# A change to a kernel

A Trainium2 kernel in raw Bass. Each change is traced through the code before it is run; then its result is given, and at the end why.

## The inputs

From the reference program:

~~~python
D_MODEL = 1024
BATCH = 1
SEQ = 256
DEPTH = 2
DEC_BATCH = 8
DEC_SEQ = 4
PAST_LEN = 2048
PAGE_SIZE = 128
MIX = D_MODEL
HEAD_DIM = 64
A_W = MIX // 4
B_W = (3 * MIX) // 8
C_W = MIX - A_W - B_W
A_DK = HEAD_DIM
A_DV = HEAD_DIM
A_HEADS = A_W // A_DV
B_BD = HEAD_DIM
B_BLOCKS = B_W // B_BD
C_DK = HEAD_DIM
C_DV = HEAD_DIM
C_HEADS = C_W // C_DV
LRU_C = 8.0
CONV_W = 4
CHUNK = 64
DN_CONV_CH = 2 * C_HEADS * C_DK + C_W
IN_SPLITS = (A_HEADS * A_DK, A_HEADS * A_DK, A_W, A_W, B_W, B_W,
             C_HEADS * C_DK, C_HEADS * C_DK, C_W, C_W, C_HEADS, C_HEADS)
N_IN = sum(IN_SPLITS)
PEER_HEADS = 8
PEER_DQ = 128
PEER_NKEYS = 128
PEER_TOPK = 16
PEER_N = PEER_NKEYS * PEER_NKEYS
PEER_BLOCK = 256
EPS = 1e-6
kernel_name = 'hymba_hgrn2_rglru_gdn_peer_step'
~~~

The reference program's inputs, by name, type and shape:

~~~text
x_prompt: float32 [1, 256, 1024]
x_sample: float32 [8, 4, 1024]
state_hgrn: float32 [2, 8, 4, 64, 64]
state_lru_h: float32 [2, 8, 384]
state_lru_conv: float32 [2, 8, 3, 384]
state_dn: float32 [2, 8, 6, 64, 64]
state_dn_conv: float32 [2, 8, 3, 1152]
c_prompt: float32 [1, 1024]
c_sample: float32 [8, 1024]
w_ada: float32 [2, 1024, 6144]
b_ada: float32 [2, 6144]
norm1_g: float32 [2, 1024]
norm2_g: float32 [2, 1024]
w_in: float32 [2, 1024, 3340]
lb_param: float32 [2, 256]
a_norm_g: float32 [2, 64]
lru_conv_w: float32 [2, 4, 384]
lru_conv_b: float32 [2, 384]
lru_wa: float32 [2, 6, 64, 64]
lru_ba: float32 [2, 384]
lru_wx: float32 [2, 6, 64, 64]
lru_bx: float32 [2, 384]
lru_L: float32 [2, 384]
dn_conv_w: float32 [2, 4, 1152]
dn_A_log: float32 [2, 6]
dn_dt_bias: float32 [2, 6]
dn_norm_g: float32 [2, 64]
w_out: float32 [2, 1024, 1024]
peer_wq: float32 [2, 1024, 1024]
peer_k1: float32 [2, 128, 64]
peer_k2: float32 [2, 128, 64]
peer_u: float32 [2, 16384, 1024]
peer_v: float32 [2, 16384, 1024]
final_norm_g: float32 [1024]
~~~

## The kernel

This version passes the check below. Parts that the changes do not touch are left out, as marked.

~~~python
from contextlib import ExitStack, contextmanager
import concourse.bass as bass
from concourse import mybir
F32 = mybir.dt.float32
BF16 = mybir.dt.bfloat16
F32R = mybir.dt.float32r
U32 = mybir.dt.uint32
ALU = mybir.AluOpType
ACT = mybir.ActivationFunctionType
AX = mybir.AxisListType.X
ds = bass.ds
P = 128
D = 1024
KD = D // P
DEPTH = 2
# ... lines 16 to 25 left out
HEADS, NKEYS, TOPK = 8, 128, 16
RING = 3
PARTS = 3
# ... lines 29 to 36 left out
XRING = 4
HC = 8
COND = 32
T_BETA = 0
# ... lines 41 to 47 left out
T_U = T_QUERY + KD
T_V = T_U + NKEYS
# ... lines 50 to 89 left out
SLOTS = HEADS * TOPK // FOLD
SPOTS = 32
# ... lines 92 to 104 left out
class Chain:
    def __init__(self, eng, sem, base=0):
        self.eng, self.sem, self.base, self.n = eng, sem, base, 0
    def __call__(self, ins):
        self.n += 1
        ins.then_inc(self.sem, 1)
        self.eng.wait_ge(self.sem, self.base + self.n)
# ... lines 112 to 120 left out
def hold(eng, sem, value, spare):
    eng.wait_ge(sem, value)
    eng.sem_inc(spare, 1)
# ... lines 124 to 146 left out
def clear(nc, sems):
    numbers = sorted(s.num for s in sems)
    first = 0
    for n in range(1, len(numbers) + 1):
        if n == len(numbers) or numbers[n] != numbers[n - 1] + 1:
            nc.sync.sem_clear(range(numbers[first], numbers[n - 1] + 1))
            first = n
@contextmanager
def signals(nc, m, names):
    ctx = ExitStack()
    m.stage += 1
    sems = {n: ctx.enter_context(nc.semaphore(f"{n}_of_{m.stage}")) for n in names.split()}
    clear_retired(nc, m)
    yield sems
    m.retired.append((ctx, sems))
def clear_retired(nc, m):
    for ctx, sems in m.retired:
        clear(nc, sems.values())
        ctx.close()
    m.retired.clear()
class Memory:
    def __init__(self, nc, ctx):
        self.retired, self.stage = [], 0
        def sb(name, shape, dtype=F32):
            return ctx.enter_context(nc.sbuf_tensor(name, shape, dtype))
        self.x = sb("x_res", [P, KD, NT])
        self.ring = sb("ring", [P, RING, D])
        parts_at = -(-nc.sbuf_base // 32) * 32
        self.parts = sb("parts", [P, PARTS, 2, D // 2], F32R)
# ... lines 176 to 189 left out
        self.first_bias = self.keep[:, 3 * P + 1:3 * P + 1 + 2 * KD]
# ... lines 191 to 193 left out
        self.loaded = [ctx.enter_context(nc.semaphore(f"tile_loaded{i}")) for i in range(RING)]
        self.fetched = [ctx.enter_context(nc.semaphore(f"row_fetched{i}")) for i in range(ROWS)]
        self.done = [ctx.enter_context(nc.semaphore(f"tile_done{i}")) for i in range(RING)]
        self.xloaded = [ctx.enter_context(nc.semaphore(f"extra_loaded{i}")) for i in range(XRING)]
        self.xdone = [ctx.enter_context(nc.semaphore(f"extra_done{i}")) for i in range(XRING)]
# ... lines 199 to 266 left out
    def wait_tile(self, eng, n):
        eng.wait_ge(self.loaded[n % RING], 16 * (n // RING + 1))
    def wait_done(self, eng, n):
        eng.wait_ge(self.done[n % RING], n // RING + 1)
def load_tiles(eng, m, stream, l, first, end):
    for n in range(first, end):
        if n >= RING:
            m.wait_done(eng, n - RING)
        eng.dma_start(m.ring[:, n % RING, :], stream[l, n, :, :]).then_inc(m.loaded[n % RING], 16)
def load_many(eng, m, stream, l, first, end):
    turns = (end - first) // RING
    with eng.Fori(0, turns) as g:
        for j in range(RING):
            n = first + j
            eng.wait_ge(m.done[n % RING], g + n // RING)
            eng.dma_start(m.ring[:, n % RING, :], stream[l, g * RING + n, :, :]).then_inc(m.loaded[n % RING], 16)
# ... lines 283 to 313 left out
    return pe.matmul(out, m.ones, m.square[:, k, :], start=(k == 0), stop=(k == KD - 1))
def root_of_mean(act, m, sums):
    return act.activation(m.rms[:, :], sums, ACT.Sqrt, bias=m.eps, scale=1.0 / D)
def part(m, q, side):
# ... lines 318 to 323 stand in the diff
        eng.wait_ge(m.loaded[t % RING], g * 16 + 16 * (t // RING + 1))
    eng.wait_ge(s["parts_used"], g * 2 * RING + (q + 1))
    eng.activation(m.parts[:, q % PARTS, 0, :], half_tile(m, t, half), ACT.Copy).then_inc(s["hi_ready"], 1)
def split_low(eng, m, s, first, g, j, half):
    t, q = first + j, 2 * j + half
    eng.wait_ge(s["hi_ready"], g * 2 * RING + (q + 1))
    eng.tensor_tensor(m.parts[:, q % PARTS, 1, :], half_tile(m, t, half), m.parts[:, q % PARTS, 0, :].bitcast(F32),
                      ALU.subtract).then_inc(m.done[t % RING] if half else s["lo_ready"], 1)
def wait_low(eng, m, s, first, g, j, half):
    t = first + j
    if half:
        eng.wait_ge(m.done[t % RING], g + (t // RING + 1))
    else:
        eng.wait_ge(s["lo_ready"], g * RING + (j + 1))
def each_tile(eng, first, end, body, ring=RING):
    assert first % ring == 0
    start, turns = first // ring, end // ring
    if turns - start == 1:
        for j in range(ring):
# ... lines 343 to 349 left out
def split_product(pe, m, s, first, g, j, hr, out, tokens, columns=None):
    for half in range(2):
        hi, lo = part(m, 2 * j + half, 0), part(m, 2 * j + half, 1)
        pe.wait_ge(s["hi_ready"], g * 2 * RING + (2 * j + half + 1))
# ... lines 354 to 363 left out
        mm.then_inc(s["parts_used"], 1)
# ... lines 365 to 367 left out
def ada_index(i):
    if i >= MODS_T:
        return T_NEXT + i - MODS_T
    return T_X + i // 2 if i % 2 else ring_tile(i)
def load_extra(eng, m, extra, stream, l, e):
    if e >= XRING:
        eng.wait_ge(m.xdone[e % XRING], e // XRING)
    eng.dma_start(extra[:, e % XRING, :], stream[l, T_X + e, :, :]).then_inc(m.xloaded[e % XRING], 16)
def ada_tile(pe, m, extra, i, ps):
    if i % 2:
        e = i // 2
        pe.wait_ge(m.xloaded[e % XRING], 16 * (e // XRING + 1))
        ada_product(pe, m, i % KD, extra[:, e % XRING, :], ps).then_inc(m.xdone[e % XRING], 1)
    else:
        t = ring_tile(i)
        m.wait_tile(pe, t)
        ada_product(pe, m, i % KD, m.ring[:, t % RING, :], ps).then_inc(m.done[t % RING], 1)
# ... lines 385 to 391 left out
    for half in range(2):
# ... lines 393 to 398 left out
def copy_rows(act, m, s, rows, ps, n):
    e = (KD * n + KD - 1) // 2
    act.wait_ge(m.xdone[e % XRING], e // XRING + 1)
    act.activation(rows, ps[:, 0:2 * P], ACT.Copy).then_inc(s["rows_out"], 1)
def copy_columns(act, m, s, ps, n, done):
    act.wait_ge(s["cols_ready"], done)
    dst, src = ada_columns(m, SECTIONS[n], ps)
    act.activation(dst, src, ACT.Copy).then_inc(s["cols_out"], 1)
def add_bias(link, m, first, end, bias):
    link(link.eng.tensor_tensor(m.mod[:, first:end, :], m.mod[:, first:end, :], spread(bias, 2, 1 + NB), ALU.add))
def norm_gain(link, m, which, norm=None):
# ... lines 410 to 423 stand in the diff
        def _(sp):
# ... lines 425 to 435 stand in the diff
            for k in range(KD):
                square_column(act, m, k, s["squares_ready"])
            act.wait_ge(s["sums_ready"], 1)
            act.wait_ge(s["keep_loaded"], 16)
            root_of_mean(act, m, ps_sum[:, 0:NT]).then_inc(s["root_ready"], 1)
            act.wait_ge(s["cond_loaded"], 16)
            act.activation(m.cond[:, :, :], m.cond[:, :, :], ACT.Silu).then_inc(s["cond_ready"], 1)
# ... lines 443 to 452 stand in the diff
            for k in range(KD):
                pe.wait_ge(s["squares_ready"], k + 1)
                mm = sum_column(pe, m, k, ps_sum[:, 0:NT])
            mm.then_inc(s["sums_ready"], 1)
            pe.wait_ge(s["cond_ready"], 1)
# ... lines 458 to 468 stand in the diff
        def _(v):
# ... lines 470 to 478 stand in the diff
def kinds(d):
    return (False, True) if d < NS else (False,)
def length(sample):
# ... lines 482 to 490 left out
def project_block(nc, m, l, hr, stream, small_in, mixc_in, state_in):
    names = ("small_loaded mixc_loaded states_loaded "
             "scaled samples_scaled samples_hi samples_lo step chain z_out tok_turned tok_out pads_ready hi_ready lo_ready "
             "lb_ready lb_out f_ready gate_copied pool_step parts_used h_hi h_lo conv_step conv_done soft_in soft_exp qkv_ready")
    SILU_AT = len(Z_ORDER) - len(SILU_Z)
    tok_rows = m.square[0:2 * C_HEADS, 0, :]
    shift, gain = m.mod[:, 0:KD, :], m.gain[:, 0, :, :]
    with signals(nc, m, names) as s, nc.psum_tensor("ps_z", [P, 4, 512], F32) as ps_z, \
# ... lines 499 to 505 stand in the diff
                s["states_loaded"], 16)
            load_many(sp, m, stream, l, RING, T_LOCAL0 + RING)
            sp.wait_ge(s["mixc_loaded"], 16)
            sp.wait_ge(s["states_loaded"], 16)
# ... lines 510 to 515 stand in the diff
            high(0)
# ... lines 517 to 529 stand in the diff
                act.wait_ge(s["tok_turned"], 1)
                act.activation(m.tok[:, 0:2, :], tok_ps[:, 0:4 * C_HEADS].rearrange("p (t c) -> p t c", t=2), ACT.Copy)
                act.wait_ge(s["pads_ready"], 4)
                act.activation(m.tok[0:32, 2, :], tok_ps[0:32, 4 * C_HEADS:6 * C_HEADS], ACT.Copy).then_inc(s["tok_out"], 1)
# ... lines 534 to 543 left out
            for t in range(1 + IN_TILES):
                for q in range(PARTS + 2 * t, min(PARTS + 2 * t + 2, 2 * (1 + IN_TILES))):
                    split_high(act, m, s, T_BETA, 0, q // 2, q % 2)
                if t == 0:
                    act.wait_ge(s["parts_used"], 2 + PARTS)
# ... lines 549 to 555 left out
                act.wait_ge(s["parts_used"], 2 * (t + 1) + PARTS)
                src = ps_z[:, t % 4, 0:NT]
                if z in CONV_Z:
                    ext = m.xb[:, z - 8, :] if z < 14 else m.xc[:, z - 14, :]
                    act.activation(ext[:, CONV - 1:XP], src[:, 0:NP], ACT.Copy)
                    act.activation(ext[:, XP:XW].rearrange("p (b s) -> p b s", b=NB)[:, :, CONV - 1:],
                                   src[:, NP:NT].rearrange("p (b s) -> p b s", b=NB), ACT.Copy).then_inc(s["z_out"], 1)
                else:
                    f = ACT.Silu if z in SILU_Z else ACT.Sigmoid if z in SIGM_Z else ACT.Gelu_apprx_tanh if z in GELU_Z else ACT.Copy
                    slot = z if z < 8 else z - 3 if z < 14 else z - 12
                    act.activation(m.zact[:, slot, :], src, f).then_inc(s["z_out"], 1)
# ... lines 567 to 579 left out
        def _(pool):
# ... lines 581 to 592 left out
            pool.tensor_tensor(lb, m.par("lb")[:, A_PAIRS:2 * A_PAIRS], m.par("lb")[:, 0:A_PAIRS], ALU.subtract).then_inc(
# ... lines 594 to 601 left out
            pool.sem_inc(s["f_ready"], 1)
# ... lines 603 to 623 left out
        def _(v):
            steps = Steps(v, s["step"])
            def scaled(k):
                v.scalar_tensor_tensor(m.h[:, k, 0:NP], m.x[:, k, 0:NP], gain[:, k, 0:1], m.rms[:, 0:NP],
                                       ALU.mult, ALU.mult).then_inc(s["scaled"], 1)
            def low(k):
# ... lines 630 to 635 stand in the diff
            steps.wait(normed)
            gained = steps(v.tensor_tensor(batched(hs), batched(hs), spread(gain[:, :, 1:], 3, NS), ALU.mult))
            scaled(1)
            steps.wait(gained)
# ... lines 640 to 643 left out
            low(1)
            v.wait_ge(s["samples_hi"], 1)
            v.tensor_tensor(hr[:, 1, :, NP:NT], hs, hr[:, 0, :, NP:NT].bitcast(F32), ALU.subtract).then_inc(s["samples_lo"], 1)
            for k in range(2, KD):
# ... lines 648 to 656 stand in the diff
                for t in tiles:
                    src, tap = ext[:, t, k:k + YW], w[:, 4 * t + k:4 * t + k + 1]
                    if k:
                        v.wait_ge(s["conv_step"], count[0] - len(tiles) + 1)
# ... lines 661 to 694 left out
            for t in range(1, 1 + IN_TILES):
# ... lines 696 to 702 left out
                if 0 <= n - CONV_AT < 4 * CONV:
# ... lines 704 to 709 left out
                    if k == CONV - 1:
                        v.wait_ge(s["conv_step"], count[0])
                        v.sem_inc(s["conv_done"], 1)
# ... lines 713 to 724 left out
                elif n == IN_TILES - 6:
                    v.wait_ge(s["f_ready"], 1)
                    link(v.tensor_copy(m.start0[:, :, :], m.hgate[1]))
                    v.sem_inc(s["gate_copied"], 1)
# ... lines 729 to 735 left out
        def _(pe):
            def turn_tokens():
                pe.wait_ge(s["z_out"], 1)
                for t in range(3):
                    n = min(P, NT - t * P)
# ... lines 741 to 747 stand in the diff
                    pe.wait_ge(s["z_out"], t - 3)
                if t == 2:
                    turn_tokens()
                split_product(pe, m, s, T_BETA, 0, t, hr, ps_z[:, t % 4, 0:NT], NT, s["h_lo"] if t == 0 else None)
def keep_busy(pe, m, out, n):
    operand = m.keep[:, 0:2 * P].bitcast(BF16)
    for _ in range(n):
        pe.matmul(out, operand[:, 0:P], operand, start=True, stop=True)
def local_block(nc, m, l, extra, stream, ps_mod):
    names = ("qt_ready gate_ps a_spread step gates_out a_ready root_in root_ready "
             "qk_sums qk_root qk_inverse qk_spread resets_ready outs_ready rows_out "
             "cols_ready cols_out")
    with signals(nc, m, names) as s, nc.psum_tensor("ps_q", [P, 7, 512], F32) as ps, nc.Block() as block:
# ... lines 761 to 787 left out
        def _(pe):
            def ada(first, end):
                for i in range(first, end):
                    if i >= KD and i % KD == 0:
                        pe.wait_ge(s["cols_out"], i // KD)
                    ada_tile(pe, m, extra, i, ps_mod)
            def turn(n):
                pe.wait_ge(s["rows_out"], n + 1)
                ada_turn(pe, m, ps_mod, rows).then_inc(s["cols_ready"], 1)
# ... lines 797 to 804 left out
            pe.sem_inc(m.done[T_GATE % RING], 1)
# ... lines 806 to 819 left out
        def _(act):
# ... lines 821 to 836 left out
            act.activation(th[:, :, :], th[:, :, :], ACT.Sqrt, scale=-1.0).then_inc(s["root_ready"], 1)
# ... lines 838 to 860 left out
        def _(v):
# ... lines 862 to 869 left out
            v.wait_ge(s["root_ready"], 1)
# ... lines 871 to 884 left out
def hgrn_block(nc, m, l, extra, stream, ps_mod):
# ... lines 886 to 892 left out
    with signals(nc, m, names) as s, nc.psum_tensor("ps_sums", [P, 3, 512], F32) as ps_sums, \
            nc.psum_tensor("ps_outer", [P, 4, 512], F32) as ps_outer, nc.Block() as block:
# ... lines 895 to 897 left out
        after = f.take(A_PAIRS, BLOCKS, HD)
# ... lines 899 to 926 left out
        def _(act):
            for tt in range(3):
# ... lines 929 to 931 left out
                act.activation(vtok[0:n, tt, :], ps_outer[0:n, tt, 2 * P:4 * P], ACT.Copy).then_inc(s["kt_out"], 1)
# ... lines 933 to 965 left out
        def _(pe):
            def distance(d):
# ... lines 968 to 972 left out
                mm.then_inc(s["sums_ready"], 1)
            def ada(first, end):
                for i in range(first, end):
                    if i % KD == 0 and i > LOCAL_ADA:
                        pe.wait_ge(s["cols_out"], (i - LOCAL_ADA) // KD)
                    ada_tile(pe, m, extra, i, ps_mod)
            def turn(n):
                pe.wait_ge(s["rows_out"], n)
                ada_turn(pe, m, ps_mod, ada_rows).then_inc(s["cols_ready"], 1)
# ... lines 982 to 1000 left out
            def products(step):
                pe.wait_ge(s["vm_ready"], step + 1)
                for pair in range(A_PAIRS):
                    if step >= 2:
                        pe.wait_ge(s[f"after{pair}"], HALF * (step - 1))
# ... lines 1006 to 1059 left out
        def _(ve):
            steps = Steps(ve, s["step"])
            summed = {}
# ... lines 1063 to 1067 left out
            def values(d):
                ve.wait_ge(s["sums_ready"], d + 1)
# ... lines 1070 to 1076 left out
                for k in kinds(d):
                    tmp[k] = compact(prod_s if k else prod_p, k, d)
                    steps.wait(summed[k])
# ... lines 1080 to 1086 left out
            for d in range(2, C):
                pairs(d)
                values(d - 1)
                if d == 2:
                    ve.sem_inc(s["sample_free"], 1)
            values(C - 1)
            steps.wait(steps.n)
            ve.sem_inc(s["values_done"], 1)
# ... lines 1095 to 1120 left out
def delta_block(nc, m, l):
    H, C, G, LEVELS = C_HEADS, HD, 2, 6
# ... lines 1123 to 1128 left out
    with signals(nc, m, names) as s, nc.psum_tensor("ps_delta", [P, 8, 512], F32) as ps, nc.Block() as block:
# ... lines 1130 to 1185 left out
        TURNS = (("k", 0, 6), ("v", 0, 6), ("q", 0, 6), ("k", 1, 7), ("v", 1, 6), ("q", 1, 6))
# ... lines 1187 to 1562 left out
        def _(v):
# ... lines 1564 to 1620 left out
            def scaled_keys(g):
                parts = vn[:, g, :, :].rearrange("p h (n c) -> p n h c", n=2)
# ... lines 1623 to 1627 left out
            def scaled_values(g):
                parts = vn[:, g, :, :].rearrange("p h (n c) -> p n h c", n=2)
# ... lines 1630 to 1635 left out
            def sample_first():
# ... lines 1637 to 1643 left out
                v.sem_inc(s["s_keys"], 1)
            def sample_second():
# ... lines 1646 to 1649 left out
                v.sem_inc(s["s_keys"], 1)
# ... lines 1651 to 1723 left out
            def new_state(c):
                high = slice(C_PAIRS * C, H * C)
# ... lines 1726 to 1746 left out
def output_block(nc, m, l, hr, stream, small_out, state_out):
    names = ("step squares_ready sums_ready root_ready inverse spread spread_read normed out_ready x_ready squares2 sums2 "
             "root2 h_ready h_hi query_ready query_out outs_saved states_saved")
    tiles = (0, 1, 5, 6, 7)
    spread_bank = (5, 6, 7, 4, 5)
    HALF = KD // 2
    with signals(nc, m, names) as s, nc.psum_tensor("ps_w", [P, 8, 512], F32) as ps, nc.Block() as block:
# ... lines 1754 to 1758 left out
        def _(sp):
            load_tiles(sp, m, stream, l, T_OUT + RING, T_QUERY)
            sp.dma_start(small_out[l, :, :], m.outs[:, :]).then_inc(s["outs_saved"], 16)
            sp.dma_start(state_out[l, :, :], m.states.rearrange("p a b c -> p (a b c)")).then_inc(s["states_saved"], 16)
# ... lines 1763 to 1766 left out
        def _(act):
            act.activation(sq[:, 0:2, :], m.mixed[:, 0:2, :], ACT.Square).then_inc(s["squares_ready"], 1)
            act.activation(sq[:, 2:5, :], m.mixed[:, 5:8, :], ACT.Square).then_inc(s["squares_ready"], 1)
            act.wait_ge(s["sums_ready"], 1)
            act.activation(norm, ps[0:12, 4, 0:NT], ACT.Sqrt, bias=m.eps[0:12, :], scale=1.0 / HD).then_inc(s["root_ready"], 1)
            for k in range(KD):
                act.wait_ge(s["x_ready"], 2 * k + 2)
# ... lines 1774 to 1776 left out
            for k in range(KD):
                act.wait_ge(s["h_ready"], 2 * k + 2)
                act.activation(hr[:, 0, k, :], m.h[:, k, 0:NP], ACT.Copy).then_inc(s["h_hi"], 1)
            for i in range(HEADS):
# ... lines 1781 to 1785 left out
                act.activation(m.query[:, h, :], ps[:, h, 0:NT], ACT.Copy).then_inc(s["query_out"], 1)
        @block.vector
        def _(v):
            link = Chain(v, s["step"])
            v.wait_ge(s["root_ready"], 1)
# ... lines 1791 to 1804 left out
            steps = Steps(v, s["step"])
# ... lines 1806 to 1811 left out
            v.wait_ge(s["x_ready"], 2 * KD)
# ... lines 1813 to 1823 left out
        def _(pe):
            def half_product(half, first, end):
                for i in range(first, end):
# ... lines 1827 to 1830 left out
                    if k in tiles:
                        pe.wait_ge(s["normed"], tiles.index(k) + 1)
# ... lines 1833 to 1837 left out
                    if i % 2:
                        mm.then_inc(m.done[t % RING], 1)
            pe.wait_ge(s["squares_ready"], 1)
            for n in range(5):
                if n == 2:
                    pe.wait_ge(s["squares_ready"], 2)
                mm = pe.matmul(ps[0:12, 4, 0:NT], m.mix("head_sum")[:, 12 * n:12 * n + 12], sq[:, n, :],
                               start=(n == 0), stop=(n == 4))
            mm.then_inc(s["sums_ready"], 1)
# ... lines 1847 to 1867 left out
            for k in range(KD):
# ... lines 1869 to 1877 left out
                mm.then_inc(m.done[t % RING], 1)
def experts_block(nc, m, l, hr, stream, spots_in):
# ... lines 1880 to 1885 left out
    with signals(nc, m, names) as s, nc.psum_tensor("ps_s", [P, 4, 512], F32) as ps_s, \
            nc.psum_tensor("ps_u", [P, RING, 512], F32) as ps_u, \
            nc.psum_tensor("ps_pick", [P, 512], F32) as ps_w, nc.Block() as block:
        @block.sync
        def _(sp):
            load_many(sp, m, stream, l, T_U + RING, T_U + SOFT)
            sp.wait_ge(s["found"], 3)
            sp.dma_start(m.spots.bitcast(F32), spots_in).then_inc(s["spots_loaded"], 16)
# ... lines 1894 to 1940 left out
        def _(act):
            act.sem_inc(s["act_out"], RING)
            act.sem_inc(s["parts_used"], PARTS)
            def scores(tt, n):
                act.wait_ge(s["score_ps"], tt + 1)
                act.activation(m.score[:, tt, 4 * n:4 * n + 4, :].rearrange("p a b -> p (a b)"), ps_s[:, n, :], ACT.Copy).then_inc(
                    s["score_out"], 1)
            def gelu(g, j):
                act.wait_ge(s["parts_used"], g * 2 * RING + (2 * (j + 1) + PARTS))
# ... lines 1950 to 1970 left out
            act.activation(m.score[:, 0, 0:4, :].rearrange("p (s n) k -> p s (n k)", s=2), ps_s[:, 0:2, 0:2 * NKEYS],
                           ACT.Copy).then_inc(s["score_out"], 1)
            each_tile(act, SCORES2, TOKENS, tile)
            act.wait_ge(s["tokens_ps"], 1)
            for n in range(2):
                tile(TOKENS // RING, n)
                act.activation(m.tokens[:, n * 512:(n + 1) * 512], ps_s[:, n, :], ACT.Copy).then_inc(s["tokens_out"], 1)
# ... lines 1978 to 1984 left out
            for kind, to in ((1, m.second_key), (2, m.gate_of)):
                act.activation(to, ps_s[:, kind, 0:NP], ACT.Copy).then_inc(s["picks_ready"], 1)
# ... lines 1987 to 1999 left out
        def _(v):
# ... lines 2001 to 2024 left out
            for tt, (heads, slot, sel) in enumerate(GROUPS):
# ... lines 2026 to 2053 left out
                if tt < 2:
                    v.sem_inc(s["found"], 1)
            first, second = GROUPS[2][2][:, 0], GROUPS[2][2][:, 1]
            rows, base = m.total[:, 0:SLOTS], m.par("row_base")
# ... lines 2058 to 2062 left out
            v.sem_inc(s["found"], 1)
            def second_half(g, j):
                v.wait_ge(s["lo_ready"], g * RING + (j + 1))
# ... lines 2066 to 2096 left out
def gates_block(nc, m, l, stream):
    GROUP = 4
    SETS = 4
    STEP = SPOTS // GROUP
    TURNS = NP // SPOTS
    GROUPS = NP // GROUP
    BANKS = 2
# ... lines 2104 to 2108 left out
    with signals(nc, m, names) as s, \
            nc.sbuf_tensor("onehot", [P, 2, SETS, GROUP, P], F32) as onehot, \
            nc.psum_tensor("ps_d", [P, BANKS, GROUP, P], F32) as ps_d, \
            nc.psum_tensor("ps_next", [P, 512], F32) as ps_next, \
            nc.psum_tensor("ps_g", [P, SETS, GROUP, P], F32) as ps_g, nc.Block() as block:
        first, second = onehot[:, 0, :, :, :], onehot[:, 1, :, :, :]
# ... lines 2115 to 2126 left out
        def _(pe):
            pe.sem_inc(s["gate_ps"], SETS)
# ... lines 2129 to 2133 left out
            def gates(q):
                pe.wait_ge(s["weighted"], q + 1)
# ... lines 2136 to 2141 left out
            def modulation(n):
                if n == KD:
                    pe.wait_ge(s["cols_out"], 1)
# ... lines 2145 to 2148 left out
            for q in range(GROUPS):
# ... lines 2150 to 2154 left out
                elif q in MOD_TURNS:
                    n = MOD_TURNS.index(q)
                    pe.wait_ge(s["rows_out"], n + 1)
                    ada_turn(pe, m, ps_next, mod_rows).then_inc(s["cols_ready"], 1)
        @block.gpsimd
        def _(pool):
            with pool.Fori(0, TURNS) as i:
                for g in range(STEP):
                    pool.wait_ge(s["gate_ps"], i * STEP + (g + 1))
                    pool.tensor_tensor(second[:, g % SETS, :, :], spread(m.iota, 1, GROUP),
                                       spread(tokens_of(m.second_key, i, g), 2, P),
                                       ALU.subtract).then_inc(s["distance_ready"], 1)
        @block.scalar
        def _(act):
# ... lines 2169 to 2176 left out
            def next_rows(n):
                last = (n + 1) * KD - 1
                act.wait_ge(s[f"mod_done{last % MOD_RING}"], last // MOD_RING + 1)
                act.activation(mod_rows, ps_next[:, 0:2 * P], ACT.Copy).then_inc(s["rows_out"], 1)
            def next_columns(n):
                act.wait_ge(s["cols_ready"], n + 1)
                dst, src = ada_columns(m, SECTIONS[MODS_T // KD + n], ps_next)
                act.activation(dst, src, ACT.Copy).then_inc(s["cols_out"], 1)
# ... lines 2185 to 2193 left out
        def _(v):
            v.sem_inc(s["first_ready"], SETS)
            v.sem_inc(s["weighted"], SETS)
# ... lines 2197 to 2203 left out
            def weigh(i, g):
                v.wait_ge(s["gate_ps"], i * STEP + (g + 1 + SETS))
                a = m.act[:, :, ds(i * SPOTS + g * GROUP, GROUP)]
                v.tensor_tensor(a, a, ps_g[:, g % SETS, :, :].rearrange("p t e -> p e t"), ALU.mult).then_inc(s["weighted"], 1)
# ... lines 2208 to 2210 left out
            with v.Fori(0, TURNS - 1) as i:
                for g in range(STEP):
                    onehots(i, g + AHEAD)
                    weigh(i, g)
            for g in range(STEP):
# ... lines 2216 to 2222 stand in the diff
    OPS = SLOTS // ROWS
    DOT = 2
    DOT_END = DOT + OPS
# ... lines 2226 to 2237 stand in the diff
            nc.Block() as block:
        spare = m.sel[:, 0:2, :, :].rearrange("p s t k -> p s (t k)")
        zeros, tmp = spare[:, 0, 0:NP].bitcast(BF16), spare[:, 1, 0:KD * NSAMP].rearrange("p (k t) -> p k t", k=KD)
        def column(g, j):
            return m.act[:, ds(g * VRING + j, 1), :].squeeze(1)
        def slot(j):
            if j < RING:
                n = T_V + j
                return m.ring[:, n % RING, :], m.loaded[n % RING], m.done[n % RING], n // RING
            return more[:, j - RING, :], s[f"loaded{j}"], s[f"done{j}"], 0
        def high(act, g, j, half):
            tile, loaded, _, base = slot(j)
            q = 2 * j + half
            if half == 0:
                act.wait_ge(loaded, g * 16 + 16 * (base + 1))
            act.wait_ge(s["parts_used"], g * 2 * VRING + (q + 1))
            act.activation(m.parts[:, q % PARTS, 0, :], tile[:, half * D // 2:(half + 1) * D // 2], ACT.Copy).then_inc(
                s["hi_ready"], 1)
        def low(v, g, j, half):
            tile, _, done, _ = slot(j)
            q = 2 * j + half
            v.wait_ge(s["hi_ready"], g * 2 * VRING + (q + 1))
            v.tensor_tensor(m.parts[:, q % PARTS, 1, :], tile[:, half * D // 2:(half + 1) * D // 2],
                            m.parts[:, q % PARTS, 0, :].bitcast(F32), ALU.subtract).then_inc(done if half else s["lo_ready"], 1)
        def low_is_there(pe, g, j, half):
            _, _, done, base = slot(j)
            if half:
                pe.wait_ge(done, g + (base + 1))
            else:
                pe.wait_ge(s["lo_ready"], g * VRING + (j + 1))
# ... lines 2268 to 2274 left out
        def _(sp):
            def load(g, j):
                tile, loaded, done, base = slot(j)
                sp.wait_ge(done, g + base)
                sp.dma_start(tile, stream[l, g * VRING + (T_V + j), :, :]).then_inc(loaded, 16)
            for j in range(RING, VRING):
                tile, loaded, _, _ = slot(j)
                sp.dma_start(tile, stream[l, T_V + j, :, :]).then_inc(loaded, 16)
            with sp.Fori(1, TURNS) as g:
                for j in range(VRING):
# ... lines 2285 to 2290 stand in the diff
            for n in range(4):
                pe.matmul(bank(n), zeros[:, 0:P], zeros[:, :], start=True, stop=False)
            def tile(g, j):
                pe.wait_ge(s["act_hi"], g * VRING + (j + 1))
                for half in range(2):
                    q = (2 * j + half) % PARTS
                    hi, lo = part(m, q, 0), part(m, q, 1)
                    pe.wait_ge(s["hi_ready"], g * 2 * VRING + (2 * j + half + 1))
                    for side in range(2):
                        if side and half == 0:
                            pe.wait_ge(s["act_lo"], g * VRING + (j + 1))
# ... lines 2302 to 2308 left out
                    mm.then_inc(s["parts_used"], 1)
            each_tile(pe, 0, VRING * (TURNS - 1), tile, VRING)
            pe.wait_ge(s["samples_ready"], 1)
# ... lines 2312 to 2314 left out
            mm.then_inc(s["samples_summed"], 1)
            each_tile(pe, VRING * (TURNS - 1), NKEYS, tile, VRING)
            for n in range(4):
                pe.matmul(bank(n), zeros[:, 0:P], zeros[:, :], start=False, stop=True).then_inc(s["summed"], 1)
            for k in range(KD):
                pe.wait_ge(s["squares_ready"], k + 1)
                mm = sum_column(pe, m, k, ps_n[:, 0:NT])
            mm.then_inc(s["sums_ready"], 1)
        @block.scalar
        def _(act):
            act.sem_inc(s["parts_used"], PARTS)
            def tile(g, j):
                act.wait_ge(s["parts_used"], g * 2 * VRING + (2 * j + PARTS - 2 * AHEAD + 2))
                act.activation(act_parts[:, j % AHEAD, 0, :], column(g, j), ACT.Copy).then_inc(s["act_hi"], 1)
                for half in range(2):
                    high(act, g, j, half)
            each_tile(act, 0, VRING * DOT_END, tile, VRING)
            act.wait_ge(s["dots_ready"], 1)
            act.activation(m.dot, m.dot, ACT.Gelu_apprx_tanh).then_inc(s["act_ready"], 1)
            each_tile(act, VRING * DOT_END, NKEYS, tile, VRING)
            act.activation(m.rms[:, 0:1], m.eps, ACT.Sqrt).then_inc(s["root_loaded"], 1)
            act.wait_ge(s["root_loaded"], 1)
# ... lines 2337 to 2342 stand in the diff
        def _(pool):
            def tile(g, j):
                pool.wait_ge(s["act_hi"], g * VRING + (j + 1))
                pool.tensor_tensor(act_parts[:, j % AHEAD, 1, :], column(g, j), act_parts[:, j % AHEAD, 0, :].bitcast(F32),
                                   ALU.subtract).then_inc(s["act_lo"], 1)
            v_rows = stream.rearrange("l t p d -> (l t p) d")
            def fetch(table, index, n, i):
                used = n if table is u_rows else OPS + n
# ... lines 2351 to 2355 left out
            for turn in range(TURNS):
                for j in range(VRING):
                    tile(turn, j)
                    for table, index, at in ((u_rows, m.u_row, DOT), (v_rows, m.v_row, ADD)):
# ... lines 2360 to 2362 left out
            each_tile(pool, VRING * TURNS, NKEYS, tile, VRING)
        @block.vector
        def _(v):
            steps = Steps(v, s["step"])
            v.memset(zeros[:, :], 0.0).then_inc(s["zeroed"], 1)
# ... lines 2368 to 2389 left out
            v.sem_inc(s["dots_ready"], 1)
            v.memset(m.tokens, 0.0).then_inc(s["weighted"], 1)
            each_tile(v, VRING * DOT_END, VRING * ADD, tile, VRING)
            v.wait_ge(s["act_ready"], 1)
            v.tensor_tensor(m.dot, m.dot, m.weight, ALU.mult).then_inc(s["weighted"], 1)
            v.wait_ge(s["weighted"], 2)
            each_tile(v, VRING * ADD, VRING * ADD_END, tile_add, VRING)
            v.wait_ge(s[f"row_used{ROWS - 1}"], 2 * OPS)
            v.sem_inc(s["samples_ready"], 1)
            each_tile(v, VRING * ADD_END, VRING * TURNS, tile, VRING)
            v.wait_ge(s["samples_summed"], 1)
            gate = 5 * KD
            gated = steps(v.tensor_tensor(batched(tmp), batched(ps_m[:, 0:KD * NSAMP].rearrange("p (k t) -> p k t", k=KD)),
                                          spread(m.mod[:, gate:gate + KD, 1:], 3, NS), ALU.mult))
            steps.wait(gated)
            v.tensor_tensor(m.x[:, :, NP:NT], m.x[:, :, NP:NT], tmp[:, :, :], ALU.add).then_inc(s["x_ready"], 1)
            scale, shift = m.mod[:, KD:2 * KD, :], m.mod[:, 0:KD, :]
            biased = steps(v.tensor_tensor(scale, scale, spread(m.par("b_ada")[:, KD:2 * KD], 2, 1 + NB), ALU.add))
            v.tensor_tensor(shift, shift, spread(m.par("b_ada")[:, 0:KD], 2, 1 + NB), ALU.add)
            steps.wait(biased)
            v.scalar_tensor_tensor(m.gain[:, 0, :, :], scale, 1.0, spread(m.par("norm1"), 2, 1 + NB), ALU.add, ALU.mult)
            each_tile(v, VRING * TURNS, NKEYS, tile, VRING)
# ... lines 2412 to 2419 stand in the diff
        def _(v):
            for k in range(KD):
                v.scalar_tensor_tensor(m.h[:, k, :], m.x[:, k, :], m.par("final")[:, k:k + 1], m.rms[:, :],
                                       ALU.mult, ALU.mult).then_inc(s["y_ready"], 1)
        @block.sync
        def _(sp):
            for q in range(4):
                k = slice(2 * q, 2 * q + 2)
# ... lines 2428 to 2439 stand in the diff
            with nc.psum_tensor("ps_mod", [P, 512], F32) as ps_mod, \
                    nc.sbuf_tensor("extra_ring", [P, XRING, D], F32) as extra:
                local_block(nc, m, l, extra, stream, ps_mod)
                hgrn_block(nc, m, l, extra, stream, ps_mod)
            delta_block(nc, m, l)
            with nc.sbuf_tensor("h_parts", [P, 2, KD, NP], F32R) as hr:
# ... lines 2446 to 2457 stand in the diff
    f = np.float32
    def cols(w):
        n = w.shape[2] // P
        return w.reshape(DEPTH, KD, P, n, P).transpose(0, 3, 2, 1, 4).reshape(DEPTH, n, P, D)
    stream = np.zeros((DEPTH, TILES, P, D), f)
    for n, section in enumerate(SECTIONS):
        rows = a["w_ada"].reshape(DEPTH, KD, P, 6, D)[:, :, :, section]
        stream[:, [ada_index(KD * n + k) for k in range(KD)]] = np.roll(rows, -1, 0) if section < 2 else rows
    stream[:, T_IN:T_LOCAL0] = cols(a["w_in"][:, :, :IN_TILES * P])[:, Z_ORDER]
    stream[:, T_BETA].reshape(DEPTH, P, KD, P)[:, :, :, :12] = \
        a["w_in"][:, :, IN_TILES * P:].reshape(DEPTH, KD, P, 12).transpose(0, 2, 1, 3)
    gate = stream[:, T_GATE].reshape(DEPTH, P, 8, P)
# ... lines 2470 to 2474 left out
    out = a["w_out"].reshape(DEPTH, KD, P, 2, D // 2)[:, OUT_K].reshape(DEPTH, KD // 2, 2, P, 2, D // 2)
    stream[:, T_OUT:T_QUERY] = out.transpose(0, 4, 1, 3, 2, 5).reshape(DEPTH, KD, P, D)
    stream[:, T_QUERY:T_U] = a["peer_wq"].reshape(DEPTH, KD, P, D)
    stream[:, T_U:T_V] = a["peer_u"].reshape(DEPTH, NKEYS, NKEYS, KD, P).transpose(0, 2, 4, 3, 1).reshape(DEPTH, NKEYS, P, D)
    stream[:, T_V:T_X] = a["peer_v"].reshape(DEPTH, NKEYS, NKEYS, D).transpose(0, 2, 1, 3)
# ... lines 2480 to 2487 left out
    first = np.concatenate([bias[0][:, :2 * KD], feat(a["norm1_g"])[0]], 1)
# ... lines 2489 to 2539 left out
    const("head_sum", heads_of.reshape(P, -1))
    const("head_spread", heads_of.transpose(2, 1, 0).reshape(12, -1))
# ... lines 2542 to 2546 left out
    spots = (spots.reshape(P, -1).view(np.uint32) >> 16).astype(np.uint16).view(f)
    def heads(v, n):
        return v.reshape(DEPTH, NB, n, 2, HD, HD).transpose(0, 3, 4, 2, 1, 5).reshape(DEPTH, P, -1)
    state = np.concatenate([heads(a["state_hgrn"], A_PAIRS), heads(a["state_dn"], C_PAIRS)], 2)
    x = np.concatenate([a["x_prompt"].reshape(NP, D), a["x_sample"].reshape(NB * NS, D)], 0)
    c = np.concatenate([a["c_prompt"], a["c_sample"], np.zeros((COND - 1 - NB, D), f)], 0)
# ... lines 2553 to 2559 stand in the diff
    y = r["y"].transpose(2, 1, 0).reshape(NT, D)
    so = {k: r["small_out"][:, :, a:b] for k, (a, b) in OUTS.items()}
    st = r["state_out"].reshape(DEPTH, 2, HD, A_PAIRS + C_PAIRS, 1 + NB, HD).transpose(0, 4, 3, 1, 2, 5)
    def heads(b0, b1, q0, q1):
        v = st[:, b0:b1, q0:q1]
        return np.ascontiguousarray(v.reshape(DEPTH, b1 - b0, 2 * (q1 - q0), HD, HD))
    def conv(v, n, nb):
        return np.ascontiguousarray(v.reshape(DEPTH, P, n, nb, 3).transpose(0, 3, 4, 2, 1).reshape(DEPTH, nb, 3, n * P))
    def vec(v, nb):
        return np.ascontiguousarray(v.reshape(DEPTH, P, B_TILES, nb).transpose(0, 3, 2, 1).reshape(DEPTH, nb, B_TILES * P))
    ap, cp = A_PAIRS, A_PAIRS + C_PAIRS
    return (np.ascontiguousarray(y[:NP].reshape(1, NP, D)), np.ascontiguousarray(y[NP:].reshape(NB, NS, D)),
# ... lines 2572 to 2585 left out
~~~

## The check

Each version is built for the chip and then run in the instruction-level simulator with its race detector on. The run must end, and the outputs must be finite and agree with the reference within bounds. A version can fail by a data race, a semaphore race, a deadlock, NaN or inf, wrong values, a read of memory that it has not written, or a refusal by the build. The simulator fills memory that was never written with NaN and refuses most reads of bytes that still belong to an earlier tile.

## Change 1, to the kernel above

~~~diff
--- before.py
+++ after.py
@@ -318,6 +318,16 @@
     return m.parts[:, q % PARTS, side, :].rearrange("p (k n) -> p k n", k=KD // 2)
 def half_tile(m, t, half):
     return m.ring[:, t % RING, half * D // 2:(half + 1) * D // 2]
+def first_high(act, m, s):
+    act.wait_ge(s["lead_loaded"], 16)
+    for half in range(2):
+        act.activation(m.parts[:, half, 0, :], half_tile(m, T_BETA, half), ACT.Copy).then_inc(s["lead_hi"], 1)
+def first_low(v, m, s):
+    for half in range(2):
+        v.wait_ge(s["lead_hi"], half + 1)
+        v.tensor_tensor(m.parts[:, half, 1, :], half_tile(m, T_BETA, half), m.parts[:, half, 0, :].bitcast(F32),
+                        ALU.subtract).then_inc(s["lead_lo"], 1)
+    v.wait_ge(s["lead_lo"], 2)
 def split_high(eng, m, s, first, g, j, half):
     t, q = first + j, 2 * j + half
     if half == 0:
@@ -410,14 +420,14 @@
     norm = m.par(("norm1", "norm2")[which]) if norm is None else norm
     scale = m.mod[:, (3 * which + 1) * KD:(3 * which + 2) * KD, :]
     link(link.eng.scalar_tensor_tensor(m.gain[:, which, :, :], scale, 1.0, spread(norm, 2, 1 + NB), ALU.add, ALU.mult))
+ADA_LOADED = " ".join(f"ada_loaded{a}" for a in range(2 * KD))
 def setup_block(nc, m, stream, x_in, c_in, keep_in):
     names = ("cond_loaded keep_loaded x_loaded cond_ready step squares_ready sums_ready root_ready rows_ready rows_out "
-             "cols_ready cols_out")
-    with signals(nc, m, names) as s, signals(nc, m, "ada_loaded0 ada_loaded1 ada_loaded2 ada_loaded3") as loaded, \
+             "cols_ready cols_out lead_loaded lead_hi lead_lo")
+    with signals(nc, m, names) as s, signals(nc, m, ADA_LOADED) as loaded, \
             nc.psum_tensor("ps_first", [P, 2, 512], F32) as ps, nc.psum_tensor("ps_sum", [P, 512], F32) as ps_sum, \
             nc.Block() as block:
         tiles = Area(m.big).take(2 * KD, D)
-        share = KD // 2
         rows = Area(m.big, 2 * KD * D).take(2, 2 * P)
         first = KD * SECTIONS.index(0)
         @block.sync
@@ -425,11 +435,12 @@
             sp.dma_start(m.x[:, :, :], x_in).then_inc(s["x_loaded"], 16)
             sp.dma_start(m.keep[:, :], keep_in).then_inc(s["keep_loaded"], 16)
             sp.dma_start(m.cond[:, :, :], c_in).then_inc(s["cond_loaded"], 16)
-            for g in range(4):
-                for i in range(share):
-                    a = g * share + i
-                    sp.dma_start(tiles[:, a, :], stream[DEPTH - 1, ada_index(first + a), :, :]).then_inc(
-                        loaded[f"ada_loaded{g}"], 16)
+            for a in range(2 * KD):
+                sp.dma_start(tiles[:, a, :], stream[DEPTH - 1, ada_index(first + a), :, :]).then_inc(
+                        loaded[f"ada_loaded{a}"], 16)
+            sp.dma_start(m.ring[:, 0, :], stream[0, 0, :, :]).then_inc(s["lead_loaded"], 16)
+            sp.sem_inc(m.loaded[0], 16)
+            load_tiles(sp, m, stream, 0, 1, RING)
         @block.scalar
         def _(act):
             act.wait_ge(s["x_loaded"], 16)
@@ -443,10 +454,10 @@
             for i in range(2):
                 act.wait_ge(s["rows_ready"], i + 1)
                 act.activation(rows[:, i, :], ps[:, i, 0:2 * P], ACT.Copy).then_inc(s["rows_out"], 1)
-            for i in range(2):
                 act.wait_ge(s["cols_ready"], i + 1)
                 dst, src = ada_columns(m, i, ps[:, i, :])
                 act.activation(dst, src, ACT.Copy).then_inc(s["cols_out"], 1)
+            first_high(act, m, s)
         @block.tensor
         def _(pe):
             pe.wait_ge(s["keep_loaded"], 16)
@@ -458,11 +469,9 @@
             for i in range(2):
                 for k in range(KD):
                     a = i * KD + k
-                    if a % share == 0:
-                        pe.wait_ge(loaded[f"ada_loaded{a // share}"], 16 * share)
+                    pe.wait_ge(loaded[f"ada_loaded{a}"], 16)
                     mm = ada_product(pe, m, k, tiles[:, a, :], ps[:, i, :])
                 mm.then_inc(s["rows_ready"], 1)
-            for i in range(2):
                 pe.wait_ge(s["rows_out"], i + 1)
                 ada_turn(pe, m, ps[:, i, :], rows[:, i, :]).then_inc(s["cols_ready"], 1)
         @block.vector
@@ -470,9 +479,11 @@
             link = Chain(v, s["step"])
             v.wait_ge(s["root_ready"], 1)
             link(v.reciprocal(m.rms[:, :], m.rms[:, :]))
-            v.wait_ge(s["cols_out"], 2)
-            add_bias(link, m, 0, 2 * KD, m.first_bias)
+            for i in range(2):
+                v.wait_ge(s["cols_out"], i + 1)
+                add_bias(link, m, KD * i, KD * (i + 1), m.first_bias[:, KD * i:KD * (i + 1)])
             norm_gain(link, m, 0, m.first_norm)
+            first_low(v, m, s)
 def blocks(x, sample, lo, hi):
     x, c = (x[:, :, NP:NT], NS) if sample else (x[:, :, 0:NP], HC)
     return x.rearrange("p a (n c) -> p a n c", c=c)[:, :, :, lo:hi]
@@ -499,7 +510,6 @@
             nc.psum_tensor("ps_tok", [P, 512], F32) as tok_ps, nc.Block() as block:
         @block.sync
         def _(sp):
-            load_tiles(sp, m, stream, l, 0, RING)
             sp.dma_start(m.small[:, :], small_in[l, :, :]).then_inc(s["small_loaded"], 16)
             sp.dma_start(m.mixc[:, :], mixc_in).then_inc(s["mixc_loaded"], 16)
             sp.dma_start(m.state0[:, :, :, :].rearrange("p a b c -> p (a b c)"), state_in[l, :, :]).then_inc(
@@ -510,6 +520,7 @@
         @block.scalar
         def _(act):
             act.sem_inc(s["parts_used"], PARTS)
+            act.sem_inc(s["hi_ready"], 2)
             def high(k):
                 act.wait_ge(s["scaled"], k + 1)
                 act.activation(hr[:, 0, k, 0:NP], m.h[:, k, 0:NP], ACT.Identity, bias=shift[:, k, 0:1]).then_inc(s["h_hi"], 1)
@@ -517,13 +528,9 @@
             high(1)
             act.wait_ge(s["samples_scaled"], 1)
             act.activation(hr[:, 0, :, NP:NT], m.h[:, :, NP:NT], ACT.Copy).then_inc(s["samples_hi"], 1)
-            high(2)
-            high(3)
-            split_high(act, m, s, T_BETA, 0, 0, 0)
-            for k in range(KD // 2, KD):
+            for k in range(2, KD):
                 high(k)
-            for q in range(1, PARTS):
-                split_high(act, m, s, T_BETA, 0, q // 2, q % 2)
+            split_high(act, m, s, T_BETA, 0, 1, 0)
             def token_rows():
                 act.activation(tok_rows, ps_z[0:2 * C_HEADS, 0, 0:NT], ACT.Copy).then_inc(s["z_out"], 1)
             def tokens():
@@ -630,6 +637,8 @@
                 v.wait_ge(s["h_hi"], k + 1)
                 v.scalar_tensor_tensor(hr[:, 1, k, 0:NP], m.h[:, k, 0:NP], shift[:, k, 0:1],
                                        hr[:, 0, k, 0:NP].bitcast(F32), ALU.add, ALU.subtract).then_inc(s["h_lo"], 1)
+            v.sem_inc(s["lo_ready"], 1)
+            v.sem_inc(m.done[T_BETA % RING], 1)
             hs = m.h[:, :, NP:NT]
             normed = steps(v.tensor_tensor(hs, m.x[:, :, NP:NT], spread(m.rms[:, NP:NT], 1, KD), ALU.mult))
             scaled(0)
@@ -648,9 +657,6 @@
                 if k + 2 < KD:
                     scaled(k + 2)
                 low(k)
-                if k == KD // 2 - 1:
-                    split_low(v, m, s, T_BETA, 0, 0, 0)
-            split_low(v, m, s, T_BETA, 0, 0, 1)
             link = Chain(v, s["chain"])
             count = [0]
             def conv(y, ext, tiles, k, w, bias=None):
@@ -741,7 +747,7 @@
                     mm = pe.matmul(tok_ps[0:n, 12 * t:12 * t + 12], tok_rows[:, t * P:t * P + n], m.ident[0:12, 0:12],
                                    start=True, stop=True)
                 mm.then_inc(s["tok_turned"], 1)
-            keep_busy(pe, m, ps_z[:, 3, :], 15)
+            keep_busy(pe, m, ps_z[:, 3, :], 12)
             pe.wait_ge(s["samples_lo"], 1)
             for t in range(1 + IN_TILES):
                 if t >= 4:
@@ -2216,7 +2222,10 @@
                 if g + AHEAD < STEP:
                     onehots(TURNS - 1, g + AHEAD)
                 weigh(TURNS - 1, g)
-def combine_block(nc, m, l, stream, u_rows):
+COMBINE = ("step zeroed summed hi_ready lo_ready parts_used act_hi act_lo x_ready squares_ready sums_ready root_loaded "
+           "root_ready samples_ready samples_summed loaded3 loaded4 loaded5 done3 done4 done5 "
+           "row_used0 row_used1 row_used2 row_used3 dots_ready act_ready weighted lead_loaded lead_hi lead_lo")
+def combine_block(nc, m, l, s, stream, u_rows, lead):
     AHEAD = 2
     assert VRING % AHEAD == 0 and 2 * VRING % PARTS == 0 and VRING == 2 * RING
     TURNS = NKEYS // VRING
@@ -2226,12 +2235,8 @@
     ADD = DOT_END + 1
     ADD_END = ADD + OPS
     assert ADD_END < TURNS
-    names = ("step zeroed summed hi_ready lo_ready parts_used act_hi act_lo x_ready squares_ready sums_ready root_loaded "
-             "root_ready samples_ready samples_summed loaded3 loaded4 loaded5 done3 done4 done5 "
-             "row_used0 row_used1 row_used2 row_used3 "
-             "dots_ready act_ready weighted")
-    with signals(nc, m, names) as s, \
-            nc.psum_tensor("ps_n", [P, 512], F32) as ps_n, nc.psum_tensor("ps_m", [P, 512], F32) as ps_m, \
+    clear_retired(nc, m)
+    with nc.psum_tensor("ps_n", [P, 512], F32) as ps_n, nc.psum_tensor("ps_m", [P, 512], F32) as ps_m, \
             nc.psum_tensor("ps_y", [P, KD, NP], F32) as ps, \
             nc.sbuf_tensor("act_parts", [P, AHEAD, 2, NP], F32R) as act_parts, \
             nc.sbuf_tensor("more_ring", [P, RING, D], F32) as more, \
@@ -2285,6 +2290,16 @@
                     load(g, j)
             for j in range(NKEYS % VRING):
                 load(TURNS, j)
+            _, _, done, base = slot(-T_V % RING)
+            sp.wait_ge(done, TURNS + 1 + base)
+            sp.dma_start(m.ring[:, 0, :], lead[l, 0, :, :]).then_inc(s["lead_loaded"], 16)
+            sp.wait_ge(s["summed"], 1)
+            sp.wait_ge(s["x_ready"], 2)
+            sp.wait_ge(s["squares_ready"], 1)
+            clear(nc, m.loaded + m.done + m.xloaded + m.xdone)
+            sp.sem_inc(m.loaded[0], 16)
+            for n in range(1, RING):
+                sp.dma_start(m.ring[:, n, :], lead[l, n, :, :]).then_inc(m.loaded[n], 16)
         @block.tensor
         def _(pe):
             pe.wait_ge(s["zeroed"], 1)
@@ -2337,6 +2352,8 @@
             for k in range(KD):
                 act.wait_ge(s["x_ready"], k + 2)
                 square_column(act, m, k, s["squares_ready"])
+            act.wait_ge(s["summed"], 1)
+            first_high(act, m, s)
             act.wait_ge(s["sums_ready"], 1)
             root_of_mean(act, m, ps_n[:, 0:NT]).then_inc(s["root_ready"], 1)
         @block.gpsimd
@@ -2412,8 +2429,10 @@
             for k in range(KD):
                 v.wait_ge(s["summed"], k // 2 + 1)
                 residual_prompt(v, m, 1, k, ps[:, k, :], s["x_ready"])
+            first_low(v, m, s)
             v.wait_ge(s["root_ready"], 1)
             steps.wait(steps(v.reciprocal(m.rms[:, :], m.rms[:, :])))
+    m.retired.append((ExitStack(), s))
 def final_block(nc, m, y_out):
     with signals(nc, m, "y_ready saved") as s, nc.Block() as block:
         @block.vector
@@ -2428,12 +2447,14 @@
                 sp.wait_ge(s["y_ready"], 2 * q + 2)
                 sp.dma_start(y_out[:, k, :], m.h[:, k, :]).then_inc(s["saved"], 16)
             sp.wait_ge(s["saved"], 64)
-def build(nc, stream, u_rows, spots_in, small_in, mixc_in, keep_in, state_in, x_in, c_in, y_out, small_out, state_out):
+            for n in range(RING):
+                sp.wait_ge(m.loaded[n], 16)
+def build(nc, stream, u_rows, spots_in, small_in, mixc_in, keep_in, state_in, x_in, c_in, lead, y_out, small_out, state_out):
     with ExitStack() as ctx:
         m = Memory(nc, ctx)
         setup_block(nc, m, stream, x_in, c_in, keep_in)
-        clear_retired(nc, m)
-        nc.all_engine_barrier()
+        combine = {n: ctx.enter_context(nc.semaphore(f"{n}_of_combine")) for n in COMBINE.split()}
+        m.retired.append((ExitStack(), combine))
         with nc.Fori(0, DEPTH, hint_back_edge=True) as l:
             with nc.sbuf_tensor("x_parts", [P, 2, KD, NT], F32R) as hr:
                 project_block(nc, m, l, hr, stream, small_in, mixc_in, state_in)
@@ -2446,12 +2467,10 @@
                 output_block(nc, m, l, hr, stream, small_out, state_out)
                 experts_block(nc, m, l, hr, stream, spots_in)
             gates_block(nc, m, l, stream)
-            combine_block(nc, m, l, stream, u_rows)
-            clear_retired(nc, m)
-            clear(nc, m.loaded + m.done + m.xloaded + m.xdone)
-            nc.all_engine_barrier()
+            combine_block(nc, m, l, combine, stream, u_rows, lead)
         final_block(nc, m, y_out)
         clear_retired(nc, m)
+        clear(nc, m.loaded)
         nc.all_engine_barrier()
 def host_layout(a):
     import numpy as np
@@ -2553,7 +2572,8 @@
     return {"stream": stream, "u_rows": a["peer_u"].reshape(-1, D),
             "spots": spots, "small": small, "mixc": mixc, "keep": keep, "state": np.ascontiguousarray(state),
             "x": np.ascontiguousarray(x.reshape(NT, KD, P).transpose(2, 1, 0)),
-            "c": np.ascontiguousarray(c.reshape(COND, KD, P).transpose(2, 1, 0))}
+            "c": np.ascontiguousarray(c.reshape(COND, KD, P).transpose(2, 1, 0)),
+            "lead": np.roll(stream[:, 0:RING], -1, 0)}
 OUTPUTS = {"y": (P, KD, NT), "small_out": (DEPTH, P, OUTS_W), "state_out": (DEPTH, P, STATE_W)}
 def host_outputs(r):
     import numpy as np
~~~

### Trace

**Step 1: the hunks.**
- `first_high`/`first_low`: split ring slot 0 into `m.parts[:, 0..1]`, using `lead_loaded`, `lead_hi`, `lead_lo`.
- `setup_block`: one semaphore per ada tile; tile 0 goes to ring 0 with `lead_loaded`; `m.loaded[0]` += 16; tiles 1 and 2 are loaded; rows and columns are handled per `i`; the bias is added per `i`.
- `project_block`: first loads removed; `hi_ready` += 2, `lo_ready` += 1, `done[0]` += 1 by hand; tile 0 splits removed; `keep_busy` 15 to 12.
- `combine_block`: semaphores come from outside the loop; it loads `lead` into the ring, clears the `m` semaphores inside the block, and runs `first_high`/`first_low`.
- `final_block`: waits for the last ring loads.
- `build`: the explicit barriers after setup and at the end of each trip go, with the clears beside them; `combine` is allocated and retired; `m.loaded` is cleared at the end.
- `host_layout`: `lead` is `stream[:, 0:RING]` rolled by one layer.

**Step 2: setup, PE against ACT.** PE for i=0 runs eight products into `ps[:, 0, :]` and increments `rows_ready`. It waits `rows_out` ≥ 1, turns into the same bank, and increments `cols_ready`. ACT waits `rows_ready` 1, copies, waits `cols_ready` 1, copies to `m.mod`, then does i=1. Is there a cycle or a bank conflict? PE's i=1 products write bank 1 while ACT reads bank 0. The Trainium skill's PSUM page forbids two engines in the same bank and quadrant, and these banks differ. Within a bank, each change of hands waits on the other engine's increment. No cycle exists.

**Step 3: setup, VectorE.** `v.wait_ge(s["cols_out"], i + 1)` precedes `add_bias(link, m, KD * i, KD * (i + 1), ...)`. Trip 0 touches mod columns 0..7 while ACT may write 8..15, which is disjoint. The bias slice is [P, 8] against [P, 8, 1+NB]. `m.keep` is known to be loaded through `root_ready`, after ACT's `keep_loaded` wait. `norm_gain` follows two chained waits.

**Step 4: setup, first tile.** `lead_loaded` reaches 16 only when the DMA has landed, and ACT waits for that. `m.loaded[0]` becomes 16 before any data: can a reader be fooled by it? Tile 0's only readers are `first_high` and `first_low`, which use `lead_loaded` and `lead_hi`. The next `loaded[0]` wait is for tile 3: 16*(3//3+1) = 32, needing the real DMA as well. VectorE ends on `lead_lo` ≥ 2, so both parts are complete when it leaves the block.

**Step 5: project, first trip.** `hi_ready` = 2, so PE's waits 1 and 2 for tile 0 pass on data finished in setup. Low parts: `lo_ready` ≥ 1 and `done[0]` ≥ 1 come from VectorE's two `sem_inc`s. ACT's `split_high(..., 0, 1, 0)` has q=2: `parts_used` ≥ 3 is met by the initial PARTS, `loaded[1]` ≥ 16 by setup's DMA, and `hi_ready` becomes 3. `split_low` for j=1 half 0 waits 3. The loop at t=0 starts at q=3 and waits `parts_used` ≥ 4, which is PE's tile 0 half 0; slot 0 of parts is then free. Counts match the old ones throughout.

SP's `load_many` waits `done[0]` ≥ 1, then overwrites ring 0. The readers of ring 0 were ACT and VectorE in the previous block, both complete by `lead_lo` 2. The new `high(2)`..`high(7)` run meets VectorE's `scaled`/`low` run, in which `scaled(k + 2)` comes before `low(k)`, so nothing hangs there.

**Step 6: combine, the slot number.** `_, _, done, base = slot(-T_V % RING)` must pick a slot used TURNS + 1 = 22 times. TURNS = 128 // 6 = 21, with 2 tiles left, so j must be 0 or 1; j = 2 would hang. IN_TILES is 3328/128 = 26, so T_LOCAL0 is 27. `SECTIONS[MODS_T // KD + n]` with two more sections of six gives MODS_T = 32, half of which (16) are in the ring, plus one gate tile: T_OUT = 44, T_QUERY = 52, T_U = 60, T_V = 188. The constants themselves are left out. Then -188 % 3 = 1, n = 189, slot ring 0, base 63. `done[0]` carries 63 on entry and 22 more makes 85 = 21 + 1 + 63. It is reached exactly after the last use.

**Step 7: combine, ring and parts reuse.** Ring 0 is overwritten after the last `low` half 1 there. Rings 1 and 2 wait for `summed` ≥ 1, which PE raises after every tile, each of which waited for `hi_ready` and its low part. `first_high` writes parts 0 and 1 after `summed` ≥ 1; the TensorE page says matmuls complete in program order, so no earlier matmul still reads them. The VectorE reads of those hi parts precede PE's low waits. Closed by `act.wait_ge(s["summed"], 1)`.

**Step 8: combine, the clear.** Could a wait on `m.loaded` or `m.done` still be open? ACT's `loaded` waits precede `hi_ready`; PE's `done` waits precede `summed`; SP's own are in order; `xloaded`/`xdone` are not used in the printed combine code. `x_ready` ≥ 2 and `squares_ready` ≥ 1 further place VectorE and ACT past their loops. After the clear, SP adds 16 to `loaded[0]`, and the two DMAs raise `loaded[1]` and `loaded[2]`, which are awaited in the next project trip. In trip 2 `done[0]` starts at 0, as in trip 1.

**Step 9: combine, deadlock.** SP's lead DMA needs only `done`; ACT needs squares, `summed`, `lead_loaded`; VectorE finishes all eight residuals before waiting `lead_hi`; PE's sums need squares only. The order SP, ACT, VectorE has no cycle.

**Step 10: loop semaphores without the barrier.** Project's `signals` allocates first, then SP clears the setup and combine numbers. Setup's numbers, once freed, may serve later blocks; on trip 2 they are cleared again at project's start, when those blocks are over and gates' set was cleared at combine's start. Project's own numbers are therefore disjoint from every number cleared there. Combine's numbers are never released to others. The ordering rests on the end of `nc.Block()`, whose synchronisation is not printed; every stage change inside the loop body already clears a retired stage there with no explicit barrier. After the last trip, final's `signals` clears combine's set; SP waits 16 on each `loaded`, then the clear follows. Live semaphores grow by 31; the total cannot be formed from printed lines.

**Step 11: data and operands.** `lead[0]` is `stream[1, 0:3]`, what trip 1 needs; `lead[1]` is loaded and unused. The dictionary's last key matches `build`'s argument after `c_in`; the caller is left out. New operands are SBUF to SBUF, of the same form as `split_high`/`split_low`. `keep_busy` with 12 only alters timing; bank 3 is overwritten later with start.

**Step 12: weighing.** No fault was found. The riskiest new access is the early DMA of the next layer's tiles into the ring, with the in-block clear; it closes on `sp.wait_ge(done, TURNS + 1 + base)` and `sp.wait_ge(s["summed"], 1)`. The residual risk is a semaphore complaint at the unbarriered loop edge, or a count limit in left-out lines. The forecast is a pass.

Verdict before the run: it passes the check (chance of passing: 82 in 100).

### Result

The version passed the check. It also gave the right result on a Trainium2 chip.

## Why change 1 passed

A near version failed with a data race:

~~~text
RaceCondition: Single-core race (core 0)
WRITE(ring) without proper synchronization with prior op READ(ring) which is Activation instruction #1186, but this WRITE is only synchronized with Activation instructions through #1184. The current op is SDMA packets on HWDGE queue of SP (qSPDynamicHW) engines 0,1,2,3,4,5,6,7,8,9,10,11,12,13,14,15 (#373 on engine 0).
Prior Instruction I-8882 : ACT Activation wait:S[parts_used_of_combine]>=255 out=[dt.float32r@parts_set+2048:[[3072, 128], [1, 512]]] in=[dt.float32@ring_set:[[3072, 128], [1, 512]], 0, 1, 0] func=ActivationFunctionType.Copy  update:S[hi_ready_of_combine]++1
[cut]
~~~

From that version to this one:

~~~diff
--- before.py
+++ after.py
@@ -2291,5 +2291,5 @@
             for j in range(NKEYS % VRING):
                 load(TURNS, j)
-            _, _, done, base = slot(0)
+            _, _, done, base = slot(-T_V % RING)
             sp.wait_ge(done, TURNS + 1 + base)
             sp.dma_start(m.ring[:, 0, :], lead[l, 0, :, :]).then_inc(s["lead_loaded"], 16)
~~~

The riskiest place is the early write of the next trip's first tile into ring 0, while this trip's last V tiles are still being split. The rule comes from the code and the message: the wait before that DMA must cover the last reads of ring 0, as the `done` of the tile that last occupied ring 0 does here.

`slot(j)` maps j to ring `(T_V + j) % RING`, so `slot(-T_V % RING)` names the j that lands on ring 0. The trace's layout sum gives T_V = 188, hence j = 1, base 189 // 3 = 63, and a wait for 21 + 1 + 63 = 85. `low` raises `done` only after `hi_ready`, so ACT's read of ring 0 is covered too.

The near version used `slot(0)`: ring 2, base 62, a wait for 84, met once j = 0 of turn 21 is finished. The message names what is then uncovered. Activation #1186 waits `parts_used_of_combine` >= 255 = 21 * 12 + 3, so g = 21, q = 2, j = 1, half 0. It reads `ring_set` at offset 0. The write was ordered only through #1184, likely j = 0's second half. That confirms TURNS = 21 and that j = 1 sits in ring 0.

The trace in hindsight. The forecast was right. Step 6 decided it: it derived j = 1, ring 0, base 63 and 85, and the near version's 255 independently confirms turn 21 and j = 1. Step 7 carries the same wait to the ring's readers.

One figure is short. Step 10 says that live semaphores grow by 31, but project's `signals` allocates its names before it clears, and the diff removes the `clear_retired` that followed `setup_block`. At that point setup's 15 + 16 are still held beside combine's 31, which is 62 more than before. Recounted: 31 names in `COMBINE`, 63 tiles on ring 0 before 189, 32 for tile 3's load.

Step 6's absolute T_V rests partly on left-out constants; the message fixes only its remainder, 2 modulo 3. Step 10 rests on the unprinted end of `nc.Block()`. The pass settles its doubts about the loop edge without explicit barriers and the semaphore count, for the checker; the separate chip run gave the right result.

To carry over. When a prefetch for the next loop trip reuses a ring slot, compute which tile last sat in that slot from the stream offset modulo the ring size, and check that the wait names that tile's semaphore and final count, or an increment raised only after that tile's readers have finished, as `summed` is for rings 1 and 2.
